# A change to a kernel

A Trainium2 kernel in raw Bass. Each change is traced through the code before it is run; then its result is given, and at the end why.

## The inputs

From the reference program:

~~~python
D_MODEL = 1024
BATCH = 1
SEQ = 1024
DEPTH = 2
DEC_BATCH = 8
DEC_SEQ = 4
PAST_LEN = 4096
PAGE_SIZE = 128
N_MIXERS = 2
N_ATTN_LAYERS = (DEPTH + 1) // 2
N_MLSTM_LAYERS = DEPTH // 2
N_META = 16
EPS = 1e-6
ATT_HEADS = 16
ATT_KV_HEADS = 4
ATT_GROUP = ATT_HEADS // ATT_KV_HEADS
ATT_HEAD_DIM = D_MODEL // ATT_HEADS
WINDOW = 128
ATT_BLOCK = 128
NUM_BUCKETS = 32
MAX_DISTANCE = 128
ML_HEADS = 4
ML_DK = (D_MODEL // 2) // ML_HEADS
ML_DV = D_MODEL // ML_HEADS
ML_CHUNK = 64
GATE_SOFTCAP = 15.0
D_FF = 4 * D_MODEL
kernel_name = "hybrid_swa_sink_mlstm_decoder_step"
~~~

The reference program's inputs, by name, type and shape:

~~~text
x_prompt: float32 [1, 1024, 1024]
x_sample: float32 [8, 4, 1024]
cache_k: float32 [1, 8, 128, 4, 64]
cache_v: float32 [1, 8, 128, 4, 64]
state_C: float32 [1, 8, 4, 128, 256]
state_n: float32 [1, 8, 4, 128]
state_m: float32 [1, 8, 4]
meta_tokens: float32 [16, 1024]
rel_table: float32 [32, 16]
norm_mix: float32 [2, 1024]
norm_mlp: float32 [2, 1024]
attn_w_qkv: float32 [1, 1024, 1536]
attn_q_norm: float32 [1, 64]
attn_k_norm: float32 [1, 64]
attn_sinks: float32 [1, 16]
attn_w_o: float32 [1, 1024, 1024]
mlstm_w_in: float32 [1, 1024, 3072]
mlstm_w_gate: float32 [1, 1024, 8]
mlstm_b_gate: float32 [1, 8]
mlstm_out_norm: float32 [1, 1024]
mlstm_w_out: float32 [1, 1024, 1024]
mlp_w_up: float32 [2, 1024, 4096]
mlp_w_down: float32 [2, 4096, 1024]
~~~

## The kernel

This version passes the check below. Parts that the changes do not touch are left out, as marked.

~~~python
from contextlib import ExitStack
import numpy as np
import concourse.bass as bass
from concourse import mybir
F32 = mybir.dt.float32
F32R = mybir.dt.float32r
ACT = mybir.ActivationFunctionType
ALU = mybir.AluOpType
AX = mybir.AxisListType.X
P = 128
D = 1024
KC = D // P
SEQ, META, NB, NS = 1024, 16, 8, 4
SAMPLE = NB * NS
BLK = 128
NBLK = SEQ // BLK
# ... lines 17 to 20 left out
TP = 3 * TG
TG1 = COL_M // 3
TILES = NBLK + 1
LAST = SAMPLE + META
EPS = 1e-6
QH, KH, HD, WIN = 16, 4, 64, 128
# ... lines 27 to 83 left out
def shape_constants():
# ... lines 85 to 93 left out
    own = (js // NS == ts // NS) & (js <= ts)
    c["own_causal"] = np.where(own, 0.0, NEG).astype(np.float32)
# ... lines 96 to 122 left out
def build(nc, a, out, scratch):
    with ExitStack() as ctx:
# ... lines 125 to 130 left out
        WLO = WHI + 16384
# ... lines 132 to 172 left out
        v_tok = at("v_tok", R0 + 8608, [P, TILES, KH * HD])
        bias = at("bias", R0 + 8608 + 9216, [P, QH, 2 * BLK])
        v_meta = at("v_meta", R0 + 8608 + 9216 + 16384, [META, KH * HD])
# ... lines 176 to 191 left out
        ps = ctx.enter_context(nc.psum_tensor("ps", [P, 8, 512], F32))
# ... lines 193 to 197 left out
        def rstd1(rows=slice(0, P)):
# ... lines 199 to 258 left out
        def chunk_mms(slot, k, kc, cols, bank, hi, lo, k_of, start, stop, w=TG):
            wh = w_hi[:, slot, :].rearrange("p (k n) -> p k n", k=kc)[:, k, cols]
            wl = w_lo[:, slot, :].rearrange("p (k n) -> p k n", k=kc)[:, k, cols]
# ... lines 262 to 271 left out
        def w_block(w, slot, k, kc, cols):
            return w[:, slot, :].rearrange("p (k n) -> p k n", k=kc)[:, k, cols]
        def pass_hi(slot, k, kc, cols, bank, hi, start, width):
            for i, w in enumerate((w_hi, w_lo)):
                for g in range(3):
                    c = slice(g * width, group_end(g, width))
                    nc.tensor.matmul(ps[:, bank + g, 0:c.stop - c.start], w_block(w, slot, k, kc, cols),
                                     hi[:, k, c], start=start and i == 0, stop=False)
        def pass_lo(slot, k, kc, cols, bank, lo, stop, width):
            for g in range(3):
                c = slice(g * width, group_end(g, width))
                last = nc.tensor.matmul(ps[:, bank + g, 0:c.stop - c.start], w_block(w_hi, slot, k, kc, cols),
# ... lines 284 to 400 left out
        for half in range(2):
            small += [(qk_gain[HD * half:HD * half + HD, 0:1], a["attn_q_norm"].rearrange("a d -> d a")),
                      (qk_gain[HD * half:HD * half + HD, 1:2], a["attn_k_norm"].rearrange("a d -> d a"))]
# ... lines 404 to 427 left out
        def turn_x_pe(pe, c):
            x_tile_wait(pe, c)
            n = x_rows(c)
            for half in range(2):
                if c in turn_free:
                    taken, count = turn_free[c][half]
                    pe.wait_ge(taken, count)
                for f in range(4):
                    last = nc.tensor.transpose(ps[:, turn_banks[c][half], f * P:f * P + n],
                                               tok(c)[:, (4 * half + f) * P:(4 * half + f + 1) * P], ident[0:n, 0:n])
                last.then_inc(xt_ready, 1)
        def take_x(eng, c, half):
            n = x_rows(c)
            eng.wait_ge(xt_ready, 2 * c + half + 1)
            src = ps[:, turn_banks[c][half], :].rearrange("p (f n) -> p f n", f=4)[:, :, 0:n]
            return x[:, 4 * half:4 * half + 4, c * P:c * P + n], src
# ... lines 444 to 661 left out
        def v_edge_pool(pool, half):
            if half:
# ... lines 664 to 732 left out
        def qkv_side_dve(dve, u, groups=range(3)):
            for g in groups:
# ... lines 735 to 741 left out
                else:
# ... lines 743 to 747 left out
                    nc.vector.tensor_copy(
                        v_tok[0:n, 4 * g:4 * g + tiles, u * P:(u + 1) * P],
# ... lines 750 to 755 left out
        def qkv_dve(dve):
            for u in range(2, 12):
# ... lines 758 to 769 left out
                if u == V_UNITS + 1:
                    dve.wait_ge(v_taken, 3)
                    nc.vector.tensor_copy(v_meta[:, 0:P], v_tok[SAMPLE:LAST, 0, 0:P]).then_inc(vmeta_done, 1)
# ... lines 773 to 787 left out
        def turns_dve(dve, n):
            src = ps[:, 6 + n % 2, 2 * BLK:4 * BLK]
            if V_TURNS <= n < CACHE_TURNS:
                t0 = 2 * (n - V_TURNS)
                nr, tiles = (P, 2) if t0 + 2 <= NBLK else (HD, 1)
                nc.vector.tensor_copy(v_tok[0:nr, t0:t0 + tiles, P:2 * P],
# ... lines 794 to 799 left out
        def last_meta_dve(dve):
            dve.wait_ge(v_taken, V_TAKEN)
            nc.vector.tensor_copy(v_meta[:, P:2 * P], v_tok[SAMPLE:LAST, 0, P:2 * P]).then_inc(vmeta_done, 1)
        def v_cross(sp, gp):
# ... lines 804 to 808 left out
            sp.dma_start(v_nat[0:HD, gp, :, :], v_tok[HD:P, 0:NBLK, gp * P:gp * P + HD]).then_inc(att_in, 16)
            sp.dma_start(v_nat[HD:P, gp, :, :], v_tok[0:HD, 1:NBLK + 1, gp * P + HD:gp * P + P]).then_inc(att_in, 16)
        def caches_v(sp):
# ... lines 812 to 816 left out
            sp.dma_start(last_v[0:HD, :], v_tok[HD:P, NBLK - 1, :]).then_inc(kv_out, 16)
            sp.dma_start(last_v[HD:BLK, :], v_tok[0:HD, NBLK, :]).then_inc(kv_out, 16)
            for b in range(NB):
                sp.dma_start(out[5][0, b, WIN - NS:WIN].rearrange("s h d -> s (h d)"),
                               v_tok[NS * b:NS * b + NS, 0, :]).then_inc(kv_out, 16)
# ... lines 822 to 838 left out
        def head_of(step, k):
            return 8 * (step // 2) + 4 * (k % 2) + 2 * (step % 2) + k // 2
# ... lines 841 to 856 left out
        NG = 4 * TILES
        P_BUFS = 4
        LAG, READY = 4, 2
        SPREAD_AT, BUILD_AT = NG // 2, NG // 2 + 4
# ... lines 861 to 866 left out
        v_nat = at("v_nat", WLO + 4096 * (10 % 4), [P, 2, NBLK, HD])
# ... lines 868 to 876 left out
        t_done, pT_ready, pv_done = sem("t_done"), sem("pT_ready"), sem("pv_done")
        o_hi_done, o_taken, vmeta_done = sem("o_hi_done"), sem("o_taken"), sem("vmeta_done")
# ... lines 879 to 891 left out
                return prob[p_buf(n)][0:META, 0:4 * META].rearrange("p (k s) -> p k s", k=4)
            return prob_all(n)[:, :].rearrange("p (k s) -> p k s", k=4)
        def probT_of(n):
            return probT[n % 3][:, :]
        def sink_at(step, k):
            return 4 * step + 2 * (k % 2) + k // 2
        def main_at(k):
            return HD * (k % 2)
        def edge_at(k):
            return BLK * (1 - k % 2)
        def scores_of(n, k):
            return ps[:, 2 * (n % 2) + k % 2, 2 * BLK * (k // 2):2 * BLK * (k // 2) + SEEN]
        def bias_of(n, step, k):
            h = head_of(step, k)
            if n % TILES == 0:
                return bias[0:META, h, BLK:BLK + META]
            return bias[:, h, 0:SEEN] if k % 2 else bias[:, h, HD:HD + SEEN]
        def block_of(n):
            step, b = divmod(n, TILES)
            return (COL_M, META, step, b) if b == 0 else (BLK * (b - 1), BLK, step, b)
        def unseen_pool(pool):
            pool.wait_ge(line_out, 16)
            nc.gpsimd.memset(unseen[:, :], NEG).then_inc(pool_made, 1)
        def att_block_scores_pe(n):
            qc, nq, step, b = block_of(n)
            gp, ip = divmod(step, 2)
            for i in range(2):
                for half, par, to, kc, w in ((0, 1, 0, -BLK, SEEN), (1, 0, 0, -HD, SEEN), (1, 1, HD, -HD, BLK),
                                             (0, 0, 0, -HD, BLK), (1, 1, 0, HD, HD), (0, 0, BLK, -BLK, HD)):
                    rows, qs = slice(HD * par, HD * par + HD), slice(HD * half, HD * half + HD)
                    last = nc.tensor.matmul(scores_of(n, 2 * i + par)[qs, to:to + w],
                                            q[rows, 4 * gp + 2 * ip + i, qc:qc + BLK][:, qs],
                                            kn[rows, gp, qc + kc:qc + kc + w], start=True, stop=True)
            return last
        def att_scores_pe(pe, n):
            qc, nq, step, b = block_of(n)
            gp, ip = divmod(step, 2)
            if n == 1:
                pe.wait_ge(pool_made, 4)
            if n >= 2:
                pe.wait_ge(s_taken, n - 1)
            if b >= 2:
                att_block_scores_pe(n).then_inc(s_done, 1)
                return
            for k in range(4):
                rows = slice(HD * (k % 2), HD * (k % 2) + HD)
                lhsT = q[rows, 4 * gp + 2 * ip + k // 2, qc:qc + nq]
                if b == 0:
                    last = nc.tensor.matmul(scores_of(n, k)[0:nq, 0:nq], lhsT, kn[rows, gp, qc:qc + nq],
                                            start=True, stop=True)
                    continue
                o = scores_of(n, k)[:, main_at(k):main_at(k) + BLK]
                if b == 1:
                    nc.tensor.matmul(o[:, 0:HD - META], ones[rows, :], unseen[rows, 0:HD - META], start=True, stop=True)
                    nc.tensor.matmul(o[:, HD - META:HD], lhsT, kn[rows, gp, COL_M:COL_M + META], start=True, stop=True)
                    nc.tensor.matmul(o[:, HD:BLK], lhsT, kn[rows, gp, qc:qc + HD], start=True, stop=True)
            if b:
                for half, kc in enumerate((qc - BLK, qc + HD)):
                    for k in range(4):
                        rows = slice(HD * (k % 2), HD * (k % 2) + HD)
                        qs = slice(HD * half, HD * half + HD)
                        o = scores_of(n, k)[qs, edge_at(k):edge_at(k) + HD]
                        if kc < 0:
                            nc.tensor.matmul(o, ones[rows, qs], unseen[rows, :], start=True, stop=True)
                        else:
                            last = nc.tensor.matmul(o, q[rows, 4 * gp + 2 * ip + k // 2, qc:qc + BLK][:, qs],
                                                    kn[rows, gp, kc:kc + HD], start=True, stop=True)
            last.then_inc(s_done, 1)
        def att_transpose_pe(pe, n):
            qc, nq, step, b = block_of(n)
            pe.wait_ge(prob_ready, n + 1)
            if n >= 1:
                pe.wait_ge(pT_ready, n)
            for k in range(4):
                pr = prob_of(n, k)
                if b:
                    pr = pr[:, main_at(k):main_at(k) + BLK]
                last = nc.tensor.transpose(ps[0:nq, 4, BLK * k:BLK * k + nq], pr, ident[0:nq, 0:nq])
            if b:
                for i in range(2):
# ... lines 972 to 978 stand in the diff
                pe.wait_ge(o_taken, n - 1)
            turns_pe(pe, n)
            if n == 0:
                pe.wait_ge(vmeta_done, 1)
            if n == 2 * TILES:
                pe.wait_ge(v_taken, V_TAKEN)
                pe.wait_ge(vmeta_done, 2)
# ... lines 986 to 1014 stand in the diff
                att_scores_pe(pe, 0)
            elif i == 1:
                qkv_side_pe(pe, V_LAST - 1, 0)
            elif i == 2:
                att_scores_pe(pe, 1)
                qkv_side_pe(pe, V_LAST - 1, 1)
            else:
                qkv_side_pe(pe, V_LAST - 1, 2)
        def att_pe(pe):
            for n in range(2, NG + 6, 2):
                if 6 <= n < NG + LAG:
                    att_transpose_pe(pe, n - 4)
                if n == NG:
                    turn_k_pe(pe, 0)
                    turn_k_pe(pe, 1)
                if n == NG + 2:
                    sample_scores_pe(pe)
                if n < NG:
                    if n == 3 * TILES - 1:
                        pe.wait_ge(qk_normed, 30)
                    att_scores_pe(pe, n)
                    att_scores_pe(pe, n + 1)
                if n == 2:
                    pe.wait_ge(qk_ln, 30)
                    pe.wait_ge(out_free, V_LAST + 1)
                    att_transpose_pe(pe, 0)
# ... lines 1041 to 1050 stand in the diff
        def att_softmax_dve(dve, n):
            qc, nq, step, b = block_of(n)
            b3 = p_buf(n)
            st = stat[0:nq, b3, :, :]
            dve.wait_ge(s_done, n + 1)
            if n >= P_BUFS:
                dve.wait_ge(t_done, n - P_BUFS + 1)
            if n == 3:
                dve.wait_ge(out_free, V_LAST + 1)
            if n == P_BUFS:
                dve.wait_ge(qk_sum, 30)
            w = SEEN if b else META
            for k in range(4):
                last = nc.vector.tensor_tensor_reduce(
                    out=prob_of(n, k), in0=scores_of(n, k)[0:nq, 0:w], in1=bias_of(n, step, k), scale=-1.0,
                    scalar=nsinks[0:nq, sink_at(step, k):sink_at(step, k) + 1], op0=ALU.add, op1=ALU.min,
                    accum_out=st[:, 1, k:k + 1])
            last.then_inc(s_taken, 1)
        def att_logit_pool(pool, n):
            qc, nq, step, b = block_of(n)
            st = stat[0:nq, p_buf(n), :, :]
            pool.wait_ge(s_taken, n + 1)
            logit, least = (st[:, j, :].rearrange("p (i a) -> p i a", i=2) for j in (2, 1))
            nc.gpsimd.tensor_tensor(logit, sinks[0:nq, 4 * step:4 * step + 4].rearrange("p (a i) -> p i a", a=2), least, ALU.add
                                    ).then_inc(logit_done, 1)
        def att_exp_act(act, n):
            qc, nq, step, b = block_of(n)
            b3 = p_buf(n)
            st = stat[0:nq, b3, :, :]
            act.wait_ge(s_taken, n + 1)
            for k in range(4):
                pr = prob_of(n, k)
                nc.scalar.activation(pr, pr, ACT.Exp, scale=-1.0, bias=st[:, 1, k:k + 1],
                                     accum_out=st[:, 3, k:k + 1])
            act.wait_ge(logit_done, n + 1)
            nc.scalar.activation(esink[0:nq, b3, :], st[:, 2, :], ACT.Exp).then_inc(exp_done, 1)
        def att_den_pool(pool, n):
            nq = block_of(n)[1]
            b3 = p_buf(n)
            st = stat[0:nq, b3, :, :]
            pool.wait_ge(exp_done, n + 1)
            nc.gpsimd.tensor_tensor(st[:, 3, :], st[:, 3, :], esink[0:nq, b3, :], ALU.add).then_inc(den_done, 1)
        def att_den_dve(dve, n):
            nq = block_of(n)[1]
            st = stat[0:nq, p_buf(n), :, :]
            dve.wait_ge(den_done, n + 1)
            nc.vector.reciprocal(st[:, 4, :], st[:, 3, :]).then_inc(rden_done, 1)
        def att_scale_pool(pool, n):
            qc, nq, step, b = block_of(n)
            b3 = p_buf(n)
            pool.wait_ge(rden_done, n + 1)
            pr = probs_of(n)
            w = SEEN if b else META
            nc.gpsimd.tensor_tensor(pr, pr, stat[0:nq, b3, 4, :].unsqueeze(2).to_broadcast([nq, 4, w]),
                                    ALU.mult).then_inc(prob_ready, 1)
        def att_pT_act(act, n):
            qc, nq, step, b = block_of(n)
            act.wait_ge(t_done, n + 1)
            if n >= 3:
                act.wait_ge(pv_done, n - 2)
            if b:
                src, dst = ps[:, 4:6, :].rearrange("p b s -> p (b s)")[:, 0:6 * BLK], probT_of(n)
            else:
                src = ps[0:nq, 4, :].rearrange("p (k s) -> p k s", k=4)[:, :, 0:nq]
                dst = probT_of(n)[0:nq, 0:4 * BLK].rearrange("p (k s) -> p k s", k=4)[:, :, 0:nq]
            nc.scalar.activation(dst, src, ACT.Copy).then_inc(pT_ready, 1)
        def o_views(n):
            qc, nq, step, b = block_of(n)
            gp, ip = divmod(step, 2)
            c = 4 * gp + 2 * ip
            src = ps[:, 6 + n % 2, 0:2 * BLK].rearrange("p (i s) -> p i s", i=2)[:, :, 0:nq]
            return src, o_hi[:, c:c + 2, qc:qc + nq], o_lo[:, c:c + 2, qc:qc + nq]
        def att_o_dve(dve, n):
            src, hi, lo = o_views(n)
            dve.wait_ge(pv_done, n + 1)
            nc.vector.tensor_copy(hi, src).then_inc(o_hi_done, 1)
            turns_dve(dve, n)
            dve.wait_ge(o_hi_done, n + 1)
            nc.vector.tensor_tensor(lo, src, hi.bitcast(F32), ALU.subtract).then_inc(o_taken, 1)
        def att_first_act(act):
# ... lines 1131 to 1135 left out
        def att_act(act):
            for n in range(READY + 1, NG + LAG):
                if n in (3, 4):
                    att_pT_act(act, n - 3)
                if n >= LAG + 2:
                    att_pT_act(act, n - LAG)
                if n <= NG:
                    att_exp_act(act, n - 1)
                if n == NG + 1:
# ... lines 1145 to 1155 left out
        def att_dve(dve):
            for n in range(2, NG + 6, 2):
# ... lines 1158 to 1161 left out
                if n < NG:
                    att_softmax_dve(dve, n)
                if n == NG:
                    turn_k_dve(dve, 0)
                    turn_k_dve(dve, 1)
                if READY < n <= NG:
                    att_den_dve(dve, n - 1)
                if n < NG:
# ... lines 1170 to 1172 left out
                if n == NG:
                    turn_k_dve(dve, 2)
                if n < NG:
                    att_den_dve(dve, n)
                if n == CACHE_TURNS + LAG + 1:
# ... lines 1178 to 1192 left out
        small += [(s_sink[64 * half:64 * half + 64, 0:1],
                   bass.AP(a["attn_sinks"].tensor, 0, [[1, QH], [0, NS], [1, 1]])) for half in range(2)]
# ... lines 1195 to 1199 left out
        def sample_loads(sp):
# ... lines 1201 to 1204 left out
            for half in range(2):
                sp.dma_start(s_bias[64 * half:64 * half + 64, :],
                               line_src(BLK - 1, [[BLK * LINE, QH], [LINE - 1, NS], [1, WIN + NS]])
                               ).then_inc(kc_in, 16)
        def spread_dve(dve):
# ... lines 1210 to 1214 left out
            for gp in range(2):
                for par in range(2):
                    g = 2 * gp + par
                    rows = slice(HD * par, HD * par + HD)
# ... lines 1219 to 1221 left out
        def turn_k_pe(pe, j):
            if j == 0:
                pe.wait_ge(kc_in, 64)
                pe.wait_ge(s_taken, NG - 1)
# ... lines 1226 to 1252 left out
        def sample_scores_pe(pe):
            pe.wait_ge(s_taken, NG)
            pe.wait_ge(k_copied, 4)
            pe.wait_ge(q_spread, 5)
            for t in range(4):
                for c, ncol, keys in ((0, WIN, lambda gp, b: kcT[:, gp, b, :]),
                                      (WIN, SAMPLE, lambda gp, b: kn[:, gp, COL_S:COL_M])):
                    for gp in range(2):
                        for half in range(2):
                            b = 2 * t + half
                            c0 = 256 * (t % 2) + c
                            o = ps[64 * half:64 * half + 64, 2 + t // 2, c0:c0 + ncol]
# ... lines 1265 to 1307 left out
        def sample_values_pe(pe):
            pe.wait_ge(sp_copied, 2)
            own = pnT[:, :, :].rearrange("p t (h r) -> p t h r", h=2)
            for gp in range(2):
                cols = slice(P * gp, P * gp + P)
                nc.tensor.matmul(ps[:, 6, 256 * gp:256 * gp + 256], v_tok[0:SAMPLE, 0, cols],
                                 own[:, :, :, 32 * gp:32 * gp + 32], start=True, stop=False)
                for b in range(NB):
                    r = 64 * (b % 2) + 32 * gp
                    last = nc.tensor.matmul(ps[:, 6, 256 * gp + 32 * b:256 * gp + 32 * b + 32], v_c[:, b, cols],
                                            pcT[:, b // 2, r:r + 32], start=False, stop=b == NB - 1)
            last.then_inc(s_turns, 1)
        def sample_o(gp, par):
            rows = slice(HD * par, HD * par + HD)
# ... lines 1322 to 1324 left out
            return src[:, :, par], hi, lo
# ... lines 1326 to 1341 left out
        def reload_x(sp):
            sp.wait_ge(s_taken, NG)
# ... lines 1344 to 1358 left out
        def wo_pe(pe):
            pe.wait_ge(w_lo_ready, U_WO + 1)
            pe.wait_ge(o_taken, NG - TILES + 4)
            group_pe(pe, U_WO, N_WO, 0, o_hi, o_lo, TG)
            pe.wait_ge(o_taken, NG - TILES + 7)
            group_pe(pe, U_WO, N_WO, 1, o_hi, o_lo, TG)
            pe.wait_ge(o_taken, NG)
# ... lines 1366 to 1395 left out
        def since(name, layer, count):
            return count + (SHARED.get(name, NG) + layer * PER_LAYER[name])
# ... lines 1398 to 1468 left out
        def mlp_sp(sp, layer, u0):
# ... lines 1470 to 1483 left out
            for half in range(2):
                slot = (r + 2 + half) % 2
                sp.dma_start(raw_k4[:, slot, :, :], down[:, 4 * i:4 * i + 4, 512 * half:512 * half + 512]
# ... lines 1487 to 1660 left out
        def mlp_act(act, layer, u0, n0, prefetch, norm=None):
# ... lines 1662 to 1672 left out
            for j in range(4):
                if j == 0:
# ... lines 1675 to 1677 left out
                    continue
# ... lines 1679 to 1873 left out
        def downs_pe(pe, layer, u0, n0, turns, units):
            _, w, _ = mlp_cols(layer)
            ups = 4 * layer
            for j in range(4, units):
                pe.wait_ge(w_lo_ready, u0 + j + 1)
                slot = (u0 + j) % 4
                for c in range(2):
# ... lines 1881 to 1885 left out
                    cols, bank = slice(P * c, P * c + P), out_banks(n0 + o)
                    early = 3 if o == 0 else 4
                    for k in range(early):
                        if o == 0:
                            pe.wait_ge(act_split, ups + k + 1)
                        pass_hi(slot, k, 4, cols, bank, act_hi, k == 0, w)
                        if turns:
                            turns(4 + o, k)
                    for k in range(early):
                        last = pass_lo(slot, k, 4, cols, bank, act_lo, k == 3, w)
                        if turns:
                            turns(4 + o, 4 + k)
                    for k in range(early, 4):
                        pe.wait_ge(act_split, ups + k + 1)
                        pass_hi(slot, k, 4, cols, bank, act_hi, False, w)
                        last = pass_lo(slot, k, 4, cols, bank, act_lo, True, w)
# ... lines 1902 to 1990 left out
        SK_STEP, SK_OUT, SK_HI, SK_LO = NG, 16, 1, 8
# ... lines 1992 to 2036 left out
        def gates_dve2(dve):
            step = [1]
            def do(ins):
                step[0] += 1
                ins.then_inc(gate_dve, 1)
                dve.wait_ge(gate_dve, step[0])
# ... lines 2043 to 2073 left out
            return step[0]
# ... lines 2075 to 2099 left out
        def s_loads(sp):
            sp.wait_ge(rows_out, 64)
            sp.wait_ge(out_ready, N_IN + 1)
            cols = [[TP, MH], [1, SAMPLE], [1, 1]]
            sp.dma_start(sc[:, 0:1], line_src(2 * MH * TP + COL_S, cols), allow_slow_non_contiguous=True
                         ).then_inc(s_in, 16)
            sp.dma_start(sc[:, 1:2], line_src(3 * MH * TP + COL_S, cols), allow_slow_non_contiguous=True
# ... lines 2107 to 2271 left out
        def og_load(sp):
            sp.wait_ge(out_ready, N_OUT)
            sp.wait_ge(og_out, 16 * (KC - 1))
            for i, cols in enumerate(OG_PARTS):
                sp.dma_start(og[:, 0:KC - 1, cols], scratch["og"][:, 0:KC - 1, cols]).then_inc(og_in[i], 16)
# ... lines 2277 to 2282 left out
        def hview(bank, n, rows=P):
# ... lines 2284 to 2367 left out
        def qs_pool(pool, c):
# ... lines 2369 to 2373 left out
            qc = qk[:, 0:MH, BLK * (c - 1):BLK * c]
            nc.gpsimd.tensor_tensor(qc, qc, w, ALU.mult).then_inc(qs_ready, 1)
# ... lines 2376 to 2582 left out
        def s_turn_pe(pe):
            pe.wait_ge(s_y, 1)
            for half in range(2):
                last = nc.tensor.transpose(ps[:, 6, P * half:P * half + P], y_s[:, P * half:P * half + P], ident)
# ... lines 2587 to 2856 left out
        def y_store_pair(sp, g, cols):
            if g < 4:
                t = 2 * g
                sp.dma_start(out[0][0, t * P:t * P + 2 * P, cols].rearrange("(t p) d -> p t d", p=P),
                             y_st[:, t:t + 2, cols]).then_inc(y_out, 16)
            else:
                sp.dma_start(out[1].rearrange("b s d -> (b s) d")[:, cols], y_st[0:SAMPLE, NBLK, cols]
# ... lines 2864 to 2939 left out
        def _(pool):
# ... lines 2941 to 2947 left out
            for n in range(NG + 1):
                if n:
                    att_den_pool(pool, n - 1)
                if n < NG:
# ... lines 2952 to 3057 left out
~~~

## The check

Each version is built for the chip and then run in the instruction-level simulator with its race detector on. The run must end, and the outputs must be finite and agree with the reference within bounds. A version can fail by a data race, a semaphore race, a deadlock, NaN or inf, wrong values, a read of memory that it has not written, or a refusal by the build. The simulator fills memory that was never written with NaN and refuses most reads of bytes that still belong to an earlier tile.

## Change 1, to the kernel above

~~~diff
--- before.py
+++ after.py
@@ -972,7 +972,7 @@
                     e = 2 * SEEN * i + BLK
                     last = nc.tensor.transpose(ps[:, 5, BLK * i:BLK * i + BLK], prob_all(n)[:, e:e + BLK], ident)
             last.then_inc(t_done, 1)
-        def att_values_pe(pe, n):
+        def att_values_ready_pe(pe, n):
             qc, nq, step, b = block_of(n)
             gp, ip = divmod(step, 2)
             if n >= 2:
@@ -986,29 +986,46 @@
             pe.wait_ge(pT_ready, n + 1)
             if n in (1, 2 * TILES + 1):
                 pe.wait_ge(att_in, 16 * 16 + (32 if n == 1 else 64))
-            o = ps[:, 6 + n % 2, 0:2 * BLK].rearrange("p (i s) -> p i s", i=2)
-            own = probT_of(n)[:, 0:4 * BLK].rearrange("p (k s) -> p k s", k=4)
-            edge = probT_of(n)[:, 4 * BLK:6 * BLK].rearrange("p (i s) -> p i s", i=2)
+        def outs_of(n):
+            return ps[:, 6 + n % 2, 0:2 * BLK].rearrange("p (i s) -> p i s", i=2)
+        def att_own_values_pe(n):
+            qc, nq, step, b = block_of(n)
+            gp = step // 2
+            o, own = outs_of(n), probT_of(n)[:, 0:4 * BLK].rearrange("p (k s) -> p k s", k=4)
             for par in range(2):
                 rows = slice(HD * par, HD * par + HD)
                 cols = slice((2 * gp + par) * HD, (2 * gp + par) * HD + HD)
                 if b == 0:
-                    last = nc.tensor.matmul(o[rows, :, 0:nq], v_meta[:, cols], own[0:nq, par:4:2, 0:nq],
+                    continue
+                nc.tensor.matmul(o[rows, :, :], v_tok[:, b - 1, cols], own[:, par:4:2, :], start=True, stop=False)
+        def att_edge_values_pe(n):
+            qc, nq, step, b = block_of(n)
+            gp = step // 2
+            o, edge = outs_of(n), probT_of(n)[:, 4 * BLK:6 * BLK].rearrange("p (i s) -> p i s", i=2)
+            if b == 0:
+                own = probT_of(n)[0:nq, 0:4 * BLK].rearrange("p (k s) -> p k s", k=4)
+                for par in range(2):
+                    cols = slice((2 * gp + par) * HD, (2 * gp + par) * HD + HD)
+                    last = nc.tensor.matmul(o[HD * par:HD * par + HD, :, 0:nq], v_meta[:, cols], own[:, par:4:2, 0:nq],
                                             start=True, stop=True)
-                else:
-                    nc.tensor.matmul(o[rows, :, :], v_tok[:, b - 1, cols], own[:, par:4:2, :], start=True, stop=False)
-            if b:
-                for half in range(1 if b == 1 else 0, 2):
-                    for par in range(2):
-                        rows = slice(HD * par, HD * par + HD)
-                        cols = slice((2 * gp + par) * HD, (2 * gp + par) * HD + HD)
-                        qs = slice(HD * half, HD * half + HD)
-                        if half == 0:
-                            v = v_nat[rows, gp, b - 2, :] if par == 0 else v_tok[rows, b - 2, cols]
-                        else:
-                            v = v_tok[rows, b, cols] if par == 0 else v_nat[rows, gp, b - 1, :]
-                        last = nc.tensor.matmul(o[rows, :, qs], v, edge[rows, :, qs], start=False, stop=half == 1)
+            for half in range(2 if b == 0 else 1 if b == 1 else 0, 2):
+                for par in range(2):
+                    rows = slice(HD * par, HD * par + HD)
+                    cols = slice((2 * gp + par) * HD, (2 * gp + par) * HD + HD)
+                    qs = slice(HD * half, HD * half + HD)
+                    if half == 0:
+                        v = v_nat[rows, gp, b - 2, :] if par == 0 else v_tok[rows, b - 2, cols]
+                    else:
+                        v = v_tok[rows, b, cols] if par == 0 else v_nat[rows, gp, b - 1, :]
+                    last = nc.tensor.matmul(o[rows, :, qs], v, edge[rows, :, qs], start=False, stop=half == 1)
             last.then_inc(pv_done, 1)
+        def att_pair_values_pe(pe, rounds):
+            for n in rounds:
+                att_values_ready_pe(pe, n)
+            for n in rounds:
+                att_own_values_pe(n)
+            for n in rounds:
+                att_edge_values_pe(n)
         def att_first_pe(pe, i):
             if i == 0:
                 pe.wait_ge(out_free, V_LAST)
@@ -1041,10 +1058,8 @@
                     att_transpose_pe(pe, 1)
                 if 6 <= n < NG + LAG:
                     att_transpose_pe(pe, n - 3)
-                if n >= 6:
-                    att_values_pe(pe, n - 5)
-                if 4 <= n < NG + LAG:
-                    att_values_pe(pe, n - 4)
+                if n >= 4:
+                    att_pair_values_pe(pe, [j for j in (n - 5, n - 4) if 0 <= j < NG])
                 if n == NG:
                     turn_k_pe(pe, 2)
                     turn_k_pe(pe, 3)
~~~

### Trace

1. The diff, hunk by hunk.
   - `att_values_pe` becomes `att_values_ready_pe`, keeping the waits on `o_taken`, `vmeta_done`, `v_taken`, `pT_ready`, `att_in` and the `turns_pe` call.
   - New `outs_of(n)` gives PSUM bank `6 + n % 2`, columns 0..255. `att_own_values_pe` holds the K=128 matmuls over `v_tok`. `att_edge_values_pe` holds the `v_meta` matmuls for b == 0, the edge matmuls otherwise, and `pv_done`.
   - `att_pair_values_pe` runs ready for all rounds, then own for all, then edge for all.
   - `att_pe` calls it with `[j for j in (n - 5, n - 4) if 0 <= j < NG]` in place of two calls.

2. Rounds covered. TILES = 9, so NG = 36, and n runs 2, 4, ..., 40. Formerly n=4 gave round 0, n=6 gave 1 and 2, n=38 gave 33 and 34, and n=40 gave 35 only, because `n < NG + LAG` is 40 < 40. Now n=4 gives (-1, 0), filtered to [0]; n=6 gives [1, 2]; n=22 gives [17, 18]; n=40 gives (35, 36), filtered to [35]. The rounds and their order are identical.

3. Does the wait on `pT_ready` for round j = n-4, now ahead of values(n-5), form a cycle? It needs `pT_ready` >= n-3. For n = 6..38 the same PE iteration has already run `att_transpose_pe(pe, n - 3)`, which holds `pe.wait_ge(pT_ready, n)` with argument n-3. That is the same count, already met before any value matmul. At n=4 and n=40 the pair is a single round. No new dependence comes from this wait.

4. Does the `o_taken` wait form one? Round j waits `o_taken` >= j-1, meaning rounds 0..j-2 taken. For pair (17, 18) this is 17, with round 16 the last needed. Round 16 belongs to pair (15, 16), whose `pv_done` came in the preceding iteration.
   DVE must reach att_o(n-6) without values(n-5). The work near it is softmax up to n+1, with `t_done` >= n-2 met by transpose n-3, and den up to n. den(n) needs exp(n), which ACT issues after pT(n-3), and that waits `pv_done` >= n-5, so rounds 0..n-6. All of these are met before the pair, so wherever the unprinted att_o calls stand in that iteration, this wait clears if they go in round order.

5. The special waits. n == 0 is alone in its pair. Round 1 is first in its pair, so its `att_in` wait stands before values(1) as before; round 19 is first in (19, 20), likewise. Round 18 is second in (17, 18): `v_taken` >= V_TAKEN and `vmeta_done` >= 2 now precede values(17).
   Is either produced by work that needs `pv_done` 18? `last_meta_dve` belongs at DVE iteration `CACHE_TURNS + LAG + 1`, which must be even, so CACHE_TURNS is odd. `turns_dve` copies two tiles per round from `V_TURNS`, 9 tiles in five rounds, the last being the one-tile case t0 = 8. So CACHE_TURNS is probably V_TURNS + 5; the constants are left out. A cycle would need CACHE_TURNS of 17 or more, thus V_TURNS at least 12 on that reading. A dozen rounds ahead of the V turns has no support in the printed shapes. With a small value the meta copy lies many iterations before 22. The deciding constants are unseen; nothing printed makes a cycle.

6. PSUM accumulation. Could the reordering clear bits between own and edge? For pair (1, 2) the order is turns(1) in bank 7, turns(2) in bank 6, own(1) in 7, own(2) in 6, edge(1) in 7, edge(2) in 6. Within each bank the sequence remains turns, own, edge. The Trainium skill's PSUM page says a first-matmul clear covers only the 2 KiB bank holding the output and the quadrants written. own(2) with `start=True` in bank 6 therefore leaves bank 7's bits alone. The two `par` outputs, rows 0..63 and 64..127, lie in separate quadrants, so par 1 does not clear par 0.

7. Does DVE touch a bank while PE writes it? DVE reads bank `6 + j % 2` only after `pv_done` >= j+1, raised by the last edge matmul of j. The TensorE page states that matmuls start and complete in program order, so that increment also covers own(j) and the turns. PE writes that bank again for j+2 only after `o_taken` >= j+1, raised by the final subtract. While DVE takes round j-1, PE is on edge(j) in the other bank. No bank is shared at one time.

8. `probT` reuse. Three buffers: pair (j-1, j) reads slots (j-1)%3 and j%3. ACT's pT(j+1) overwrites slot (j-2)%3 after `act.wait_ge(pv_done, n - 2)`, which is j-1, so round j-2 has finished. pT(j+2) takes slot (j-1)%3 and waits `pv_done` >= j, thus edge(j-1). Since own(j-1) precedes edge(j-1), both reads are covered.

9. Round shapes.
   - For b = 0 (rounds 0, 9, 18, 27), own issues nothing. Edge uses `probT_of(n)[0:nq, 0:512]` with nq = 16 viewed as [16, 4, 128], then `[:, par:4:2, 0:16]`, the same elements as before. `v_meta` has 16 rows, so K matches. The later loop is range(2, 2), empty, and `last` is set.
   - For b = 1, range(1, 2) gives two matmuls.
   - For b = 5, range(0, 2) gives four, with `b - 2` = 3.
   - For b = 8, `v_tok[rows, 8, cols]` lies inside 9 tiles and `v_nat[..., 7, :]` inside 8.
   
   `pv_done` rises exactly once per round.

10. Early reads of V. own(2) runs before edge(1), but after ready(1), which held the `att_in` wait. own(19) and own(20) follow ready(18), whose `v_taken` wait covers the second group of `v_tok`. Round 17 reads only gp 0. No operand is read ahead of its producer wait.

11. Weighing. No printed line yields a race, wrong data or an unwritten read. The riskiest change is round 18's waits moving ahead of values(17), resting on unseen turn constants; for the general pair the wait in transpose(n-3) and the previous pair's `pv_done` close the cycle. The forecast is that it passes.

Verdict before the run: it passes the check (chance of passing: 90 in 100).

### Result

The version passed the check. It also gave the right result on a Trainium2 chip.

## Why change 1 passed

A near version failed with a data race:

~~~text
PsumBankConflict: PSUM bank conflict (core 0): DVE READ(ps) and the earlier PE WRITE(ps) both use PSUM bank 7, partitions 0-31, and nothing orders them: the earlier instruction is PE instruction #1522 and engine DVE is only synchronized with PE instructions through #1519.
Prior Instruction I-8160 :  PE Matmult out=[dt.float32@ps_set+3648:[[4096, 64], [128, 2], [1, 64]]] in=[dt.float32@probT2_111_set+576:[[768, 64], [128, 2], [1, 64]], dt.float32@v_tok_84_set+2048:[[2304, 64], [1, 64]]] start_tensor_calc=False stop_tensor_calc=True tile_size=(64, 64) tile_position=(0, 0) 
[cut]
~~~

From that version to this one:

~~~diff
--- before.py
+++ after.py
@@ -997,10 +997,6 @@
                 cols = slice((2 * gp + par) * HD, (2 * gp + par) * HD + HD)
                 if b == 0:
-                    last = nc.tensor.matmul(o[rows, :, 0:nq], v_meta[:, cols], own[0:nq, par:4:2, 0:nq],
-                                            start=True, stop=True)
-                else:
-                    nc.tensor.matmul(o[rows, :, :], v_tok[:, b - 1, cols], own[:, par:4:2, :], start=True, stop=False)
-            if b == 0:
-                last.then_inc(pv_done, 1)
+                    continue
+                nc.tensor.matmul(o[rows, :, :], v_tok[:, b - 1, cols], own[:, par:4:2, :], start=True, stop=False)
         def att_edge_values_pe(n):
             qc, nq, step, b = block_of(n)
@@ -1008,6 +1004,10 @@
             o, edge = outs_of(n), probT_of(n)[:, 4 * BLK:6 * BLK].rearrange("p (i s) -> p i s", i=2)
             if b == 0:
-                return
-            for half in range(1 if b == 1 else 0, 2):
+                own = probT_of(n)[0:nq, 0:4 * BLK].rearrange("p (k s) -> p k s", k=4)
+                for par in range(2):
+                    cols = slice((2 * gp + par) * HD, (2 * gp + par) * HD + HD)
+                    last = nc.tensor.matmul(o[HD * par:HD * par + HD, :, 0:nq], v_meta[:, cols], own[:, par:4:2, 0:nq],
+                                            start=True, stop=True)
+            for half in range(2 if b == 0 else 1 if b == 1 else 0, 2):
                 for par in range(2):
                     rows = slice(HD * par, HD * par + HD)
~~~

The delicate place is the pair (17, 18), the only two-round pair whose second round has b == 0. DVE takes round 17 on a bare count, `dve.wait_ge(pv_done, n + 1)`, that is 18. The count means "round 17 finished" only if increments arrive in round order.

The code keeps that order. The `v_meta` matmuls of a b == 0 round sit in `att_edge_values_pe`, and the one `last.then_inc(pv_done, 1)` ends that function. The last loop of `att_pair_values_pe` therefore raises 18 after edge(17) and 19 after round 18. The Trainium skill states that matmuls complete in program order, so the count also covers own(17).

The near version incremented for b == 0 inside the own function. There own(18) raised `pv_done` to 18 before edge(17). The message fits exactly: `v_tok` offset 2048 is tile 8 with columns from 0, `probT2` is 17 % 3, and `ps` offset 3648 is bank 7, column 64. That is round 17's edge matmul for half 1, par 0. It is PE #1522, while DVE is ordered only through #1519, three earlier: the last own(18) matmul.

The rule is the message's: the two accesses to one bank need an order. The Trainium skill makes such an overlap a hardware error; the near version on a chip is not run.

The trace in hindsight. Step 7 decided it: `pv_done` >= j+1 is raised by the last edge matmul of j, and step 9 adds one increment per round. Neither worked out the sharp case, that round 18's increment must follow edge(17). Step 11 instead named "round 18's waits moving ahead of values(17)" as the riskiest change; the near run shows that the position of round 18's increment was at least as delicate. Step 5 rested on the left-out `V_TURNS` and `CACHE_TURNS` and guessed that they are small. The pass settles that no deadlock arises there, though not the constants themselves. The round lists, wait counts, `probT` slots and shapes recount correctly.

To carry over. When the matmuls of paired rounds are split into phases and a consumer waits on a bare count, check that every round's increment, special rounds included, still comes after all writes of the earlier rounds that the count stands for.
